# A change to a kernel

A Trainium2 kernel in raw Bass. Each change is traced through the code before it is run; then its result is given, and at the end why.

## The inputs

From the reference program:

~~~python
D_MODEL = 1024
BATCH = 1
SEQ = 256
DEPTH = 2
GRID_W = 64
CTX_LEN = 256
CONV_CH = 256
CONV_WIDTH = 31
NAT_HEADS = 4
NAT_HEAD_DIM = 64
NAT_W = NAT_HEADS * NAT_HEAD_DIM
NAT_KH = 8
NAT_KW = 16
FNET_GROUPS = 4
FNET_GROUP_DIM = 64
FNET_W = FNET_GROUPS * FNET_GROUP_DIM
GQA_Q_HEADS = 8
GQA_KV_HEADS = 2
GQA_HEAD_DIM = 64
GQA_Q_W = GQA_Q_HEADS * GQA_HEAD_DIM
GQA_KV_W = GQA_KV_HEADS * GQA_HEAD_DIM
GQA_WINDOW = 128
GQA_BLOCK = 128
ROPE_BASE = 10000.0
PEER_HEADS = 8
PEER_N_KEYS = 128
PEER_N_EXPERTS = PEER_N_KEYS * PEER_N_KEYS
PEER_TOPK = 16
PEER_D_KEY = 256
PEER_CHUNK = 128
N_BRANCH = 4
LN_EPS = 1e-5
NEG_INF = -1e30
DEEPNORM_ALPHA = (2 * DEPTH) ** 0.25
DEEPNORM_BETA = (8 * DEPTH) ** -0.25
IN_SIZES = (2 * CONV_CH, NAT_W, NAT_W, NAT_W, FNET_W, GQA_Q_W, GQA_KV_W, GQA_KV_W, N_BRANCH * D_MODEL)
IN_TOTAL = sum(IN_SIZES)
kernel_name = "hybrid_parallel_branch_peer_diffusion_block"
_drawn_inputs = setup_inputs
def setup_inputs(seed: int = 0) -> dict:
    key = jax.random.key(seed)
    ks = jax.random.split(key, 28)
    f32 = jnp.float32
    D = D_MODEL
    L = DEPTH
    def nrm(k, shape, s):
        return jax.random.normal(k, shape, f32) * s
    return {
        "x": nrm(ks[0], (BATCH, SEQ, D), 1.0),
        "c": nrm(ks[1], (BATCH, D), 1.0),
        "ctx": nrm(ks[2], (BATCH, CTX_LEN, D), 1.0),
        "c_ctx": nrm(ks[3], (D,), 1.0),
        "w_ada": nrm(ks[4], (L, D, 6 * D), D ** -0.5),
        "b_ada": nrm(ks[5], (L, 6 * D), 0.01),
        "w_in": nrm(ks[6], (L, D, IN_TOTAL), D ** -0.5),
        "b_in": nrm(ks[7], (L, IN_TOTAL), 0.01),
        "conv_w": nrm(ks[8], (L, CONV_WIDTH, CONV_CH), CONV_WIDTH ** -0.5),
        "conv_b": nrm(ks[9], (L, CONV_CH), 0.01),
        "conv_ln_g": 1.0 + nrm(ks[10], (L, CONV_CH), 0.1),
        "conv_ln_b": nrm(ks[11], (L, CONV_CH), 0.01),
        "nat_rpb": nrm(ks[12], (L, NAT_HEADS, 2 * NAT_KH - 1, 2 * NAT_KW - 1), 0.1),
        "gqa_sink": nrm(ks[13], (L, GQA_Q_HEADS), 1.0),
        "w_branch_a": nrm(ks[14], (L, CONV_CH, D), CONV_CH ** -0.5),
        "w_branch_b": nrm(ks[15], (L, NAT_W, D), NAT_W ** -0.5),
        "w_branch_c": nrm(ks[16], (L, FNET_W, D), FNET_W ** -0.5),
        "w_branch_d": nrm(ks[17], (L, GQA_Q_W, D), GQA_Q_W ** -0.5),
        "w_out": nrm(ks[18], (L, D, D), D ** -0.5 * DEEPNORM_BETA),
        "ln1_g": 1.0 + nrm(ks[19], (L, D), 0.1),
        "ln1_b": nrm(ks[20], (L, D), 0.01),
        "peer_wq": nrm(ks[21], (L, D, PEER_HEADS * PEER_D_KEY), D ** -0.5),
        "peer_k1": nrm(ks[22], (L, PEER_HEADS, PEER_N_KEYS, PEER_D_KEY // 2), (PEER_D_KEY // 2) ** -0.5),
        "peer_k2": nrm(ks[23], (L, PEER_HEADS, PEER_N_KEYS, PEER_D_KEY // 2), (PEER_D_KEY // 2) ** -0.5),
        "peer_u": nrm(ks[24], (L, PEER_N_EXPERTS, D), D ** -0.5),
        "peer_v": nrm(ks[25], (L, PEER_N_EXPERTS, D), DEEPNORM_BETA),
        "ln2_g": 1.0 + nrm(ks[26], (L, D), 0.1),
        "ln2_b": nrm(ks[27], (L, D), 0.01),
    }
def setup_inputs(seed=0):
    import zlib
    import numpy as np
    out = dict(_drawn_inputs(seed))
    spreads = {}
    factors = {'b_in': 4.754,
     'conv_b': 16.24,
     'conv_ln_b': 22.208,
     'nat_rpb': 5.342,
     'gqa_sink': 8.0,
     'ln2_b': 2.857}
    for name, (base, spread) in spreads.items():
        noise = np.random.default_rng([zlib.crc32(name.encode()), seed]).standard_normal(out[name].shape)
        drawn = base * np.exp(spread * noise) if base else spread * noise
        out[name] = __import__('jax').numpy.asarray(drawn.astype(out[name].dtype))
    for name, factor in factors.items():
        out[name] = (out[name] * factor).astype(out[name].dtype)
    return out
~~~

## The kernel

This version passes the check below. Parts that the changes do not touch are left out, as marked.

~~~python
import concourse.bass as bass
from concourse import mybir
from contextlib import ExitStack
F32 = mybir.dt.float32
BF16 = mybir.dt.bfloat16
U32 = mybir.dt.uint32
ALU = mybir.AluOpType
ACT = mybir.ActivationFunctionType
AX = mybir.AxisListType.X
D = 1024
P = 128
TOK = 256
TT = TOK // P
KD = D // P
# ... lines 15 to 24 left out
HEADS, TOPK, NKEY = 8, 16, 128
# ... lines 26 to 32 left out
C_NV, C_GQ, C_GK, C_GV, C_GATE = 8, 12, 16, 17, 18
# ... lines 34 to 41 left out
TILE = 2 * D
# ... lines 43 to 51 left out
    def __init__(self, layer, stream, units, own, tiles=tuple(range(TT)), weights=None):
        self.l, self.s, self.units, self.own, self.tiles, self.weights = layer, stream, units, own, tiles, weights
# ... lines 54 to 57 left out
        self.l, self.s, self.f, self.front, self.early, self.apart = layer, stream, f, front, early, apart
# ... lines 59 to 80 left out
SCRIPT = [("ada", 0, 0, 4), ("norm", KV0), ("ada", 0, 4, 8), ("norm", FL0), ("front", KV0), ("front", FL0),
          ("back", BL0),
          ("norm", FC0), ("front", FC0), ("back", BC0),
          ("after", 0, 0, SLACK), ("residual", LAT0, 0), ("after", 0, 1, SLACK), ("residual", LAT0, 1),
          ("norm", FL1), ("front", FL1), ("early", BL1),
          ("after", 1, 0, SLACK), ("residual", CTX0, 0), ("norm", KV1A), ("front", KV1A),
          ("after", 1, 1, 0), ("residual", CTX0, 1),
          ("norm", KV1B), ("front", KV1B), ("back", BL1),
          ("after", 2, 0, SLACK), ("residual", LAT1, 0), ("after", 2, 1, 0), ("residual", LAT1, 1)]
SHARE = {"ada": 1.0, "ln": 1.5, "unit": 0.9, "fft": 0.9, "rope": 1.2, "job": 2.0, "conv": 1.3, "gate": 1.1, "out": 0.9,
         "sum": 1.5, "rows": 2.5, "wq": 0.95, "sel": 2.5, "res": 2.0,
# ... lines 92 to 94 left out
class Weave:
# ... lines 96 to 100 left out
    def run(self, parts, experts, tile_ready=None):
        credit = 0.0
        for what, *args in SCRIPT:
# ... lines 104 to 121 left out
            if what == "residual":
# ... lines 123 to 126 left out
    def add(self, ins):
        self.n += 1
        ins.then_inc(self.sem, 1)
        return ins
    def wait(self):
        self.eng.wait_ge(self.sem, self.n)
    def link(self, ins):
        self.add(ins)
        self.wait()
def attention_jobs():
    return [(br, c, qt) for br, pairs in ((0, NAT_H // 2), (1, GQA_H // 2)) for c in range(pairs) for qt in range(TT)]
JOBS = attention_jobs()
NORM_COUNTS = dict(stat=1, std=1, xn=TT)
TURN_COUNTS = dict(xnT=TT, u_ready=TT)
LN_COUNTS = {**NORM_COUNTS, **TURN_COUNTS}
CONV_COUNTS = dict(conv_done=1, cmean=1, csq=1, cvar=1, cstd=1, cnorm=1, ya=1)
# ... lines 143 to 153 stand in the diff
    if r.own:
        n["unit"] += 6
        n["unit_act"] += 6
        if r.s == 0:
            n.update(ropemm=1, roped=1)
    return n
def build(nc, x, ctx, ccols, cols_c, w_ada, w_rows, w_in, w_gate, w_out, w_q, w_key, b_in, nat_bias, gqa_sink, peer_uv0, peer_uv1,
          ident_c, wave_c, band_c, iota_c, strip_c, out):
    es = ExitStack()
    with es:
# ... lines 164 to 167 left out
        def part(of, at, shape, dt=F32):
# ... lines 169 to 182 left out
        scratch = sb("scratch", [P, TT, D])
        W = sb("W", [P, NW, SLOT])
        X = sb("X", [P, 2, TT, D])
# ... lines 186 to 196 left out
        ident = sb("ident", [P, P])
# ... lines 198 to 208 left out
        gT = sb("gT", [P, 2, TOK])
        eT = sb("eT", [P, 2, TOK], U32)
# ... lines 211 to 218 left out
        mv = sb("mv", [P, TT, 2])
        sd = sb("sd", [P, TT])
# ... lines 221 to 234 left out
        scr = scratch[:, :, :].rearrange("p t d -> p (t d)")
# ... lines 236 to 256 left out
        isel_a = part(mix, 2 * TILE - 2 * HEADS * TOPK, [2, HEADS * TOPK])
# ... lines 258 to 271 left out
        ts = part(small, 1024, [HEADS, TOPK])
# ... lines 273 to 279 left out
        PS = es.enter_context(nc.psum_tensor("PS", [P, 8 * 512], F32))
        kept_gates = nc.dram_tensor("kept_gates", [KD, P, KEPT * TOK], F32, kind="Internal").ap()
        xrows = nc.dram_tensor("xrows", [3, TT, 2, GRP, NR, 3, D // 2], BF16, kind="Internal").ap()
        def bank(i, a=0, b=512):
            return PS[:, i * 512 + a:i * 512 + b]
        def two(i):
            return PS[:, i * 512:(i + 2) * 512]
# ... lines 287 to 320 left out
            def at(self, n, v):
                return v + self.base.get(n, 0)
        at_of = {}
# ... lines 324 to 361 left out
        def y_of(f, tt):
            return ysb[:, :] if tt == 0 else scratch[:, 1, :] if f == CTX0 else y_second
# ... lines 364 to 374 left out
        def _(sp):
# ... lines 376 to 400 left out
            def ada(l, lo, hi):
                for i in range(lo, hi):
                    wtile(ada_p, i + 1, w_ada[i])
                    if l == 0 and i == 2:
                        sp.dma_start(X[:, 1], ctx[0].rearrange("(t p) d -> p t d", p=P)).then_inc(x_land[1], 16)
                    if l == 0 and i == 7:
                        layer_rows(0)
                        sp.dma_start(X[:, 0], x[0].rearrange("(t p) d -> p t d", p=P)).then_inc(x_land[0], 16)
# ... lines 409 to 439 left out
            def back(b):
# ... lines 441 to 459 left out
                    wtile(a["wo"], a.at("wo", 2 * t + 2), w_out[l, t])
# ... lines 461 to 468 left out
                for t in range(8):
                    wtile(a["wo"], a.at("wo", KD + 2 * t + 2), w_q[l, t])
                    if t == 2:
                        sp.wait_ge(a["xnT"], a.at("xnT", TT))
                        sp.dma_start(scr, w_key[l]).then_inc(a["kT_land"], 16)
            def early(b):
                a, before = at_of["early", b], at_of["back", BC0]
                sp.wait_ge(before["sel_s"], before.at("sel_s", 2 * TT))
# ... lines 477 to 480 left out
            def residual(f, tt):
                if f == LAT1:
                    a = at_of["residual", f]
                    sp.wait_ge(a["x_new"], a.at("x_new", tt + 1))
                    sp.dma_start(out[0, tt * P:(tt + 1) * P], X[:, 0, tt, :]).then_inc(out_s, 16)
# ... lines 486 to 493 left out
        def _(pool):
# ... lines 495 to 531 left out
            def front(r):
                for tt in r.tiles:
                    yield "ln"
                if r.own:
                    taps[r] = convolve(r)
                for n in range(len(r.units)):
                    for half in range(2):
                        yield "unit"
                        if r.own and n >= 5:
                            next(taps[r], None)
                if r is FL1:
                    yield "sel"
                    yield TILE_READY
                if r.own:
# ... lines 546 to 567 left out
            def back(b):
# ... lines 569 to 582 left out
                if b.apart:
# ... lines 584 to 586 left out
                    for q in range(8):
                        yield "sel"
# ... lines 589 to 600 left out
                for q in range(8):
                    yield "sel"
                yield TILE_READY
            def residual(f, tt):
                for q in range(3):
                    yield "res"
            weave = woven["pool"] = Weave()
            asked = [0]
            def ask(n):
                q, n = n // TOK, n % TOK
                f = ORDER[q]
# ... lines 612 to 618 stand in the diff
                if whole >= SLOTS:
                    pool.wait_ge(weighed, (whole - SLOTS) // GRP + 1)
                if b.apart and n < SLOTS:
                    pool.wait_ge(a["wo"], a.at("wo", KD + 16 + 2 * n + 2))
                t = token(n // GRP, n % GRP)
                slot, _ = slot_of(q, n)
                pool.indirect_dma_start(ring[:, slot, :], None, (peer_uv0, peer_uv1)[b.l],
                                        bass.IndirectOffsetOnAxis(eT[:, f % 2, t:t + 1], 0)).then_inc(expert_land[slot], 16)
# ... lines 627 to 634 left out
            weave.run(dict(ada=ada, norm=norm, front=front, early=early, back=back, residual=residual), experts(), ask_ahead)
        @block.tensor
        def _(pe):
# ... lines 638 to 670 left out
            def transposes(a, normed, tiles=tuple(range(TT))):
                for n, tt in enumerate(tiles):
                    pe.wait_ge(normed["xn"], normed.at("xn", n + 1))
                    for k in range(KD):
                        last = T.transpose(bank(2 + 2 * tt + k // 4, (k % 4) * P, (k % 4 + 1) * P),
                                           scratch[:, tt, k * P:(k + 1) * P], ident[:, :])
                    last.then_inc(a["xnT"], 1)
                    yield "ln"
            def row(at, col):
                for k in range(KD):
                    last = T.matmul(bank(at + k // 4, (k % 4) * P, (k % 4 + 1) * P),
                                    col[:, k:k + 1].to_broadcast([P, P]), ident[:, :], start=True, stop=True)
                return last
            front_slots = {}
            def front(r):
                a = at_of["front", r]
# ... lines 687 to 689 left out
                yield from transposes(a, at_of["norm", r], r.tiles)
# ... lines 691 to 721 left out
                if r is FL1:
                    b = at_of["back", BC0]
                    pe.wait_ge(b["sel"], b.at("sel", TT))
                    T.transpose(bank(5, 0, P), isel_s[:, 0, :], ident[:, :])
                    T.transpose(bank(5, P, 2 * P), ts[:, :, :].rearrange("p h k -> p (h k)"), ident[:, :])\
                        .then_inc(b["selT"], 1)
                    pe.wait_ge(b["sel_s"], b.at("sel_s", 2 * TT))
# ... lines 729 to 830 left out
            def turned(at, src):
                for k in range(KD):
                    last = T.transpose(bank(at + k // 4, (k % 4) * P, (k % 4 + 1) * P), src(k), ident[:, :])
                return last
            def apart(b, a):
# ... lines 836 to 838 left out
                row(4, cols[:, l, R_L1:R_L1 + KD]).then_inc(a["rowp"], 1)
                row(6, cols[:, l, R_L1 + KD:R_L1 + 2 * KD]).then_inc(a["rowp"], 1)
                pe.wait_ge(a["xn"], a.at("xn", 1))
                turned(2, lambda k: scratch[:, 0, k * P:(k + 1) * P]).then_inc(a["xnT"], 1)
# ... lines 843 to 845 left out
                keys = part(W[:, arrived(), :], 0, [SEG, NKEY])
                def unit(tt, u):
# ... lines 848 to 850 left out
                    if n >= 2:
                        pe.wait_ge(a["wo_s"], a.at("wo_s", KD + n - 1))
# ... lines 853 to 856 left out
                    last.then_inc(a["wo"], 1)
                def scores(tt, c):
                    n = 4 * tt + c
                    pe.wait_ge(a["wo_s"], a.at("wo_s", KD + 16 * tt + 4 * c + 4))
                    if n == 0:
                        pe.wait_ge(a["x_mid"], a.at("x_mid", TT))
# ... lines 863 to 868 left out
                for u in range(16):
# ... lines 870 to 872 left out
                    if u == 6:
                        pe.wait_ge(a["xn"], a.at("xn", TT))
                        pe.wait_ge(a["xread"], a.at("xread", 1))
                        turned(0, lambda k: scratch[:, 1, k * P:(k + 1) * P]).then_inc(a["xnT"], 1)
                for u in range(16):
                    unit(1, u)
                    if u == 0:
# ... lines 880 to 892 stand in the diff
                pe.wait_ge(a["sc_s"], a.at("sc_s", 8))
                for q in range(8):
                    if q == 7:
                        pe.wait_ge(a["sel"], a.at("sel", TT))
                        T.transpose(bank(5, 0, P), isel[:, 0, :], ident[:, :])
                        T.transpose(bank(5, P, 2 * P), ts[:, :, :].rearrange("p h k -> p (h k)"), ident[:, :])\
                            .then_inc(a["selT"], 1)
                        pe.wait_ge(a["sel_s"], a.at("sel_s", 2 * TT))
                    yield "sel"
# ... lines 902 to 904 left out
            def back(b):
                a, l, s = at_of["back", b], b.l, b.s
# ... lines 907 to 969 left out
                for n in range(KD):
                    if n % 2 == 0:
                        slot = arrived()
                    if n >= 4:
                        pe.wait_ge(a["wo_s"], a.at("wo_s", n - 3))
# ... lines 975 to 979 left out
                    last.then_inc(a["wo"], 1)
                    yield "out"
                pe.wait_ge(a["wo_s"], a.at("wo_s", KD))
# ... lines 983 to 991 left out
                for q in range(2):
                    pe.wait_ge(a["rsum"], a.at("rsum", q + 1))
                    row(2 + 2 * q, cols[:, l, R_L1 + q * KD:R_L1 + (q + 1) * KD]).then_inc(a["rowp"], 1)
                yield "sum"
                yield "sum"
                pe.wait_ge(a["x_mid"], a.at("x_mid", TT))
# ... lines 998 to 1005 left out
                for u in range(21):
                    if u < 16:
# ... lines 1008 to 1011 left out
                        if u >= 2:
                            pe.wait_ge(a["wo_s"], a.at("wo_s", KD + u - 1))
# ... lines 1014 to 1019 left out
                        last.then_inc(a["wo"], 1)
                    else:
                        yield "wq"
                    if u >= 4 and (u % 4 == 1 and u < 16 or u == 16):
                        c = (u - 1) // 4 - 1 if u < 16 else 3
                        pe.wait_ge(a["wo_s"], a.at("wo_s", KD + 4 * c + 4))
                        if c == 0:
                            pe.wait_ge(a["kT_land"], a.at("kT_land", 16))
# ... lines 1028 to 1037 left out
                for q in range(8):
                    if q == 7:
                        pe.wait_ge(a["sel"], a.at("sel", 1))
                        T.transpose(bank(4, 0, P), isel[:, 0, :], ident[:, :])
                        T.transpose(bank(4, P, 2 * P), ts[:, :, :].rearrange("p h k -> p (h k)"), ident[:, :])\
                            .then_inc(a["selT"], 1)
                        pe.wait_ge(a["sel_s"], a.at("sel_s", 2))
                    yield "sel"
                yield TILE_READY
            def residual(f, tt):
                a = at_of["residual", f]
                l, s = OF[f].l, OF[f].s
                r0, r1, r2 = row_banks(f, tt)
# ... lines 1051 to 1054 left out
                row(r1, cols[:, l, R_L2:R_L2 + KD]).then_inc(a["rows2"], 1)
                yield "res"
                pe.wait_ge(a["y_mixed"], a.at("y_mixed", tt + 1))
                if r2 == r1:
                    pe.wait_ge(a["y_scaled"], a.at("y_scaled", tt + 1))
                row(r2, cols[:, l, R_L2 + KD:R_L2 + 2 * KD]).then_inc(a["rows2"], 1)
                pe.wait_ge(a["x_new"], a.at("x_new", tt + 1))
                yield "res"
            def experts():
                for q, f in enumerate(ORDER):
# ... lines 1065 to 1079 left out
                    for n in range(TOK):
                        g, k = n // GRP, n % GRP
                        whole = q * TOK + n
                        if n == 0:
                            pe.wait_ge(a["sel_s"], a.at("sel_s", 2))
# ... lines 1085 to 1111 left out
        def _(act):
            A = nc.scalar.activation
            act.wait_ge(first, 16 * 4)
            act.wait_ge(set_up, 7)
            A(silu_c[:, :, 0:2], cc[:, :, :], ACT.Silu).then_inc(silu_s, 1)
            for s_ in range(2):
                act.wait_ge(crow_p, s_ + 1)
                A(crow[:, s_, :], two(6 * s_), ACT.Copy).then_inc(crow_s, 1)
            def ada_copy(l, i, pb):
# ... lines 1121 to 1123 left out
                A(stage_c[:, i % 2, :], bank(pb, 0, 2 * P), ACT.Copy).then_inc(ada_c, 1)
# ... lines 1125 to 1133 left out
            def spread(a, n, tiles, t0=0):
                act.wait_ge(a["stat"], a.at("stat", n + 1))
                A(sd[:, t0:t0 + tiles], mv[:, t0:t0 + tiles, 1:2].rearrange("p t a -> p (t a)"), ACT.Sqrt, bias=eps[:, 0:1])\
                    .then_inc(a["std"], 1)
# ... lines 1138 to 1150 left out
            def front(r):
# ... lines 1152 to 1179 left out
                for q in range(4):
                    act.wait_ge(a["unit"], a.at("unit", nu + q + 1))
                    A(fs[:, q // 2, q % 2, :], bank(2 + q, 0, TOK), ACT.Copy).then_inc(a["unit_act"], 1)
                    if q % 2:
                        yield "fft"
                for q in range(2):
                    act.wait_ge(a["unit"], a.at("unit", nu + 4 + q + 1))
                    A(yb[:, 4 + q, :], bank(2 + q, 0, TOK), ACT.Copy).then_inc(a["unit_act"], 1)
# ... lines 1188 to 1191 left out
            def conv(a, l):
                yield "conv"
                act.wait_ge(a["cvar"], a.at("cvar", 1))
                A(hstd[:, :], bank(2, TOK, 2 * TOK), ACT.Sqrt, bias=eps[:, 0:1]).then_inc(a["cstd"], 1)
                act.wait_ge(a["cnorm"], a.at("cnorm", 1))
                for q in range(2):
                    last = A(yb[:, q, :], hacc[:, q, :], ACT.Silu, scale=cols[:, l, R_CG + q:R_CG + q + 1],
# ... lines 1199 to 1201 left out
            def gates(a, l):
                for j in range(KD):
                    for g in range(NB):
# ... lines 1205 to 1209 left out
                        A(sg[:, n % 2, :], bank(2 + n % 4, 0, TOK), ACT.Tanh, scale=0.5,
                          bias=cols[:, l, C_GATE + g * KD + j:C_GATE + g * KD + j + 1]).then_inc(a["sig"], 1)
                        yield "gate"
            def early(b):
                a, l = at_of["early", b], b.l
                yield from conv(a, l)
                for n in range(4 * KD):
# ... lines 1217 to 1227 left out
                    A(to, bank(2 + n % 4, 0, TOK), ACT.Tanh, scale=0.5,
# ... lines 1229 to 1238 left out
            def apart(b, a):
# ... lines 1240 to 1245 left out
                def unit(tt, u):
                    n = 16 * tt + u
                    act.wait_ge(a["wo"], a.at("wo", KD + n + 1))
                    A(qT[:, u // 4 % 2, u % 4, tt * P:(tt + 1) * P], bank(2 + u % 2, 0, P), ACT.Copy).then_inc(a["wo_s"], 1)
                def scores(tt, c):
# ... lines 1251 to 1254 left out
                    A(to, bank(4 + c % 2), ACT.Copy).then_inc(a["sc_s"], 1)
# ... lines 1256 to 1258 left out
                spread(a, 0, 1, 0)
                spread(a, 1, 1, 0)
                spread(a, 2, 1, 1)
                act.wait_ge(mod_s, mod_count(l, 1))
                modulate_tile(0)
                spread(a, 3, 1, 1)
# ... lines 1265 to 1270 left out
                    if u == 12:
                        rows_out(0)
                for u in range(16):
                    unit(1, u)
                    if u == 0:
# ... lines 1276 to 1283 stand in the diff
                for q in range(8):
                    if q == 7:
                        chosen(b, a, 1, 5)
                    yield "sel"
                yield TILE_READY
                rows_out(1)
                yield "rows"
            def stored(b, a, tt):
                to, last = xrows[b.f, tt], (GRP - 1) * NR
# ... lines 1293 to 1301 stand in the diff
            def back(b):
                a, l, s = at_of["back", b], b.l, b.s
                w = 2 * TOK if s == 0 else TOK
                def exps(n):
                    br, c, qt = JOBS[n]
                    q, ex = n % 3, exp_of(s, n)
                    act.wait_ge(a["sm"], a.at("sm", n + 1))
                    for e in range(2):
                        last = A(ex[:, e, :], ex[:, e, :], ACT.Exp, bias=st[:, q, 4 + e:5 + e],
                                 accum_out=st[:, q, 6 + e:7 + e])
                    if br:
                        last = A(st[:, q, 8:10], st[:, q, 8:10], ACT.Exp)
                    last.then_inc(a["exp"], 1)
                def probs(n):
# ... lines 1316 to 1318 left out
                    if s == 0:
                        A(PT[:, 0:w], bank(4), ACT.Copy)
                        A(PT[:, w:2 * w], bank(0), ACT.Copy).then_inc(a["pts"], 1)
                    else:
                        A(PT[:, 0:2 * w], bank(4), ACT.Copy).then_inc(a["pts"], 1)
                def outputs(n):
                    br, c, qt = JOBS[n]
                    act.wait_ge(a["O"], a.at("O", n + 1))
                    A(yb[:, (2, 6)[br] + c, qt * P:(qt + 1) * P], bank(5, 0, P), ACT.Copy).then_inc(a["y"], 1)
# ... lines 1328 to 1342 left out
                for n in range(KD):
                    yield "out"
                    act.wait_ge(a["wo"], a.at("wo", n + 1))
                    A(oT[:, n, :], bank(2 + n % 4, 0, TOK), ACT.Copy, scale=mod[:, l, s, 16 + n:17 + n])\
                        .then_inc(a["wo_s"], 1)
                    yield "out"
                if b.apart:
                    yield from apart(b, a)
                    return
                for q in range(4):
                    if q == 2:
                        spread(a, 0, TT)
# ... lines 1355 to 1358 left out
                for u in range(21):
                    yield "wq"
                    if u < 16:
                        act.wait_ge(a["wo"], a.at("wo", KD + u + 1))
                        A(qT[:, u // 4 % 2, u % 4, :], bank(2 + u % 2, 0, TOK), ACT.Copy).then_inc(a["wo_s"], 1)
# ... lines 1364 to 1367 left out
                    if u >= 4 and (u % 4 == 1 and u < 16 or u == 16):
# ... lines 1369 to 1371 left out
                        for tt in range(TT):
                            act.wait_ge(a["sc_ps"], a.at("sc_ps", 2 * c + tt + 1))
                            A(segs[:, c % 2, tt, :], bank(4 + tt), ACT.Copy).then_inc(a["sc_s"], 1)
                    yield "wq"
                for q in range(8):
                    if q == 7:
                        chosen(b, a, 0, 4)
                    yield "sel"
                yield TILE_READY
            def residual(f, tt):
                a = at_of["residual", f]
# ... lines 1383 to 1386 left out
            def experts():
                for q, f in enumerate(ORDER):
# ... lines 1389 to 1396 left out
                    for n in range(TOK):
# ... lines 1398 to 1403 left out
                        if k == GRP - 1:
                            act.wait_ge(summed, q * NG + g + 1)
                            A(ge[:, g % 2, :], hdot[:, g % 2, :], ACT.Gelu).then_inc(gelu_s, 1)
                            if g + 2 < NG:
                                x_rows(g + 2)
                            if g % NR == NR - 1:
                                tt = g // NR
                                act.wait_ge(weighed, q * NG + g + 1)
                                if q:
                                    r = at_of["residual", ORDER[q - 1]]
                                    act.wait_ge(r["x_new"], r.at("x_new", tt + 1))
# ... lines 1415 to 1417 left out
                                A(y_of(f, tt), two(6), ACT.Copy).then_inc(y_out, 1)
# ... lines 1419 to 1422 left out
        def _(dve):
# ... lines 1424 to 1436 left out
            def spread(a, n, tiles, t0=0):
                dve.wait_ge(a["std"], a.at("std", n + 1))
                ch.link(V.reciprocal(sd[:, t0:t0 + tiles], sd[:, t0:t0 + tiles]))
            def normalised(dst, src, t):
                return V.tensor_scalar(dst, src, mv[:, t, 0:1], sd[:, t:t + 1], ALU.subtract, ALU.mult)
            def normed_rows(a, s, turn, tiles=tuple(range(TT))):
                stats([X[:, s, tt, :] for tt in tiles], a["stat"], tiles[0])
                spread(a, turn, len(tiles), tiles[0])
                for tt in tiles:
# ... lines 1446 to 1448 left out
                    normalised(scratch[:, tt, :], X[:, s, tt, :], tt).then_inc(a["xn"], 1)
# ... lines 1450 to 1562 left out
            def conv(a):
# ... lines 1564 to 1566 left out
                V.tensor_tensor(hsq[:, :, :], hacc[:, :, :], hacc[:, :, :], ALU.mult).then_inc(a["csq"], 1)
# ... lines 1568 to 1570 left out
                V.tensor_tensor(hacc[:, :, :], hacc[:, :, :], hstd[:, :].unsqueeze(1).to_broadcast([P, 2, TOK]),
                                ALU.mult).then_inc(a["cnorm"], 1)
# ... lines 1573 to 1619 left out
            def merge(a):
                for j in range(KD):
                    kept = W[:, merge_slot[j], 0:KEPT * TOK].rearrange("p (g t) -> p g t", g=KEPT)
                    for m in range(2):
# ... lines 1624 to 1626 left out
                        V.scalar_tensor_tensor(to, kept[:, 1 + m, :], 1.0, bank(2 + n % 4, TOK, 2 * TOK), ALU.add, ALU.mult)\
# ... lines 1628 to 1635 left out
            def back(b):
                a, l, s = at_of["back", b], b.l, b.s
# ... lines 1638 to 1641 left out
                def bounded(n):
# ... lines 1643 to 1659 left out
                    if br:
                        of_c = sink[:, c:GQA_H:GQA_H // 2]
                        ch.link(V.tensor_tensor(st[:, q, 2:4], st[:, q, 2:4], of_c, ALU.max))
                        ch.link(V.tensor_scalar(st[:, q, 4:6], st[:, q, 2:4], -1.0, None, ALU.mult))
                        V.tensor_tensor(st[:, q, 8:10], of_c, st[:, q, 4:6], ALU.add).then_inc(a["sm"], 1)
                    else:
                        V.tensor_scalar(st[:, q, 4:6], st[:, q, 2:4], -1.0, None, ALU.mult).then_inc(a["sm"], 1)
                def normed(n):
# ... lines 1668 to 1675 left out
                    for e in range(2):
                        last = V.tensor_scalar(stage_c[:, d, e * P:(e + 1) * P], ident[:, :], st[:, q, 10 + e:11 + e], None,
                                               ALU.mult)
# ... lines 1679 to 1701 left out
                if b.apart:
                    yield from apart(b, a)
                    return
                for tt in range(TT):
                    dve.wait_ge(a["resT"], a.at("resT", tt + 1))
                    V.scalar_tensor_tensor(scratch[:, tt, :], X[:, s, tt, :], ALPHA, two(2 + 2 * tt), ALU.mult, ALU.add)\
                        .then_inc(a["rsum"], 1)
# ... lines 1709 to 1721 stand in the diff
                for tt in range(TT):
                    rows_ = two(2 + 2 * tt)
                    dve.wait_ge(a["urow"], a.at("urow", tt + 1))
                    ch.link(V.tensor_copy(xs[:, tt, 0, :], rows_))
                    V.tensor_tensor(xtmp, rows_, xs[:, tt, 0, :], ALU.subtract).then_inc(a["xread"], 1)
                    dve.wait_ge(a["xread"], a.at("xread", tt + 1))
                    ch.link(V.tensor_copy(xs[:, tt, 1, :], xtmp))
                    ch.link(V.tensor_tensor(xtmp, xtmp, xs[:, tt, 1, :], ALU.subtract))
# ... lines 1730 to 1732 left out
                for u in range(21):
                    yield "wq"
                    if u >= 5:
# ... lines 1736 to 1738 left out
                        top16([(v16[:, tt * SEG + g, :], i16[:, tt * SEG + g, :],
                                segs[:, c % 2, tt, (g % 4) * NKEY:(g % 4 + 1) * NKEY], rest[:, tt, :]) for tt in range(TT)])
# ... lines 1741 to 1745 left out
            def second_selection():
                a, f = at_of["back", BC0], at_of["front", FL1]
                dve.wait_ge(f["xnT"], f.at("xnT", TT))
                dve.wait_ge(a["selT"], a.at("selT", 1))
                candidates(1, 0, HEADS, cand_s)
                for q in range(4):
                    top16([(ts[:, g, :], pos[:, g, :], cand_s[:, g, :], cand_rest_s[:, g % 2, :]) for g in (2 * q, 2 * q + 1)])
# ... lines 1753 to 1760 left out
                joined(isel_s)
            def selection(a, tt, index):
                candidates(tt, 0, HEADS, cand)
                for q in range(4):
                    top16([(ts[:, g, :], pos[:, g, :], cand[:, g, :], cand_rest[:, g, :]) for g in (2 * q, 2 * q + 1)])
                    yield "sel"
                bounded_pairs(a)
                decoded(0, HEADS, dec)
                yield "sel"
                for e in range(2):
                    picked(tt, 0, HEADS, e, hot, index)
                    if e == 0:
                        yield "sel"
                joined(index)
                yield "sel"
                weighted(a, tt)
                yield "sel"
# ... lines 1778 to 1788 left out
            def decoded(h0, nh, dec):
# ... lines 1790 to 1794 left out
                ch.add(V.tensor_scalar(dec[:, 1, :], dec[:, 0, :], float(PAIR_C), -float(PAIR_C), ALU.max, ALU.add))
                ch.add(V.tensor_copy(dec[:, 2, :], ab[:, 1, m0:m1]))
                ch.link(V.tensor_scalar(dec[:, 3, :], dec[:, 0, :], 8.0, 8.0, ALU.is_ge, ALU.mult))
                ch.add(V.tensor_single_scalar(ab[:, 0, m0:m1], ab[:, 0, m0:m1], 3, ALU.logical_shift_right))
                ch.add(V.scalar_tensor_tensor(dec[:, 4, :], dec[:, 0, :], float(PAIR_C), dec[:, 2, :],
                                              ALU.is_lt, ALU.mult))
                ch.link(V.scalar_tensor_tensor(dec[:, 5, :], dec[:, 0, :], float(PAIR_B), dec[:, 3, :],
                                               ALU.is_lt, ALU.mult))
                ch.add(V.tensor_tensor(abf[:, 0, m0:m1], ab[:, 0, m0:m1], dec[:, 1, :], ALU.add))
                ch.link(V.tensor_tensor(abf[:, 1, m0:m1], dec[:, 4, :], dec[:, 5, :], ALU.add))
            def picked(tt, h0, nh, e, hot, index):
# ... lines 1806 to 1811 left out
                ch.link(V.tensor_tensor(one4, one4, iv[:, :, e, :].unsqueeze(2).to_broadcast([P, nh, TOPK, TOPK]), ALU.mult))
                ch.link(V.reduce_sum(index[:, e, m0:m1], one, AX))
            def joined(index):
                ch.link(V.scalar_tensor_tensor(index[:, 0, :], index[:, 0, :], float(NKEY), index[:, 1, :],
                                               ALU.mult, ALU.add))
            def bounded_pairs(a):
                ch.link(V.tensor_copy(hsum[:, 0, :], ts[:, :, 0:1].rearrange("p h k -> p (h k)")))
                V.tensor_tensor(ts[:, :, :], ts[:, :, :], hsum[:, 0, :].unsqueeze(2).to_broadcast([P, HEADS, TOPK]),
                                ALU.subtract).then_inc(a["tsub"], 1)
            def weighted(a, tt):
                dve.wait_ge(a["texp"], a.at("texp", tt + 1))
                ch.link(V.reduce_sum(hsum[:, 1, :], ts[:, :, :], AX))
                ch.link(V.reciprocal(hsum[:, 1, :], hsum[:, 1, :]))
                V.tensor_tensor(ts[:, :, :], ts[:, :, :], hsum[:, 1, :].unsqueeze(2).to_broadcast([P, HEADS, TOPK]),
                                ALU.mult).then_inc(a["sel"], 1)
            def apart(b, a):
                s = b.s
                def summed_row(tt):
                    dve.wait_ge(a["resT"], a.at("resT", tt + 1))
# ... lines 1831 to 1842 stand in the diff
                    spread(a, 2 * tt + 1, 1, tt)
                    normalised(scratch[:, tt, :], X[:, s, tt, :], tt).then_inc(a["xn"], 1)
                def split(tt):
                    rows_, spare = (two(2), xtmp) if tt else (two(0), scratch[:, 0, :])
                    dve.wait_ge(a["urow"], a.at("urow", tt + 1))
                    ch.link(V.tensor_copy(xs[:, tt, 0, :], rows_))
                    V.tensor_tensor(spare, rows_, xs[:, tt, 0, :], ALU.subtract).then_inc(a["xread"], 1)
                    dve.wait_ge(a["xread"], a.at("xread", tt + 1))
                    ch.link(V.tensor_copy(xs[:, tt, 1, :], spare))
                    ch.link(V.tensor_tensor(spare, spare, xs[:, tt, 1, :], ALU.subtract))
# ... lines 1853 to 1856 left out
                stats([scratch[:, 0, :]], a["stat"], 0)
# ... lines 1858 to 1860 left out
                stats([scratch[:, 1, :]], a["stat"], 1)
# ... lines 1862 to 1867 left out
                for c in range(4):
                    dve.wait_ge(a["sc_s"], a.at("sc_s", c + 1))
                    for g in (4 * c, 4 * c + 2):
                        top16([(v16[:, g + e, :], i16[:, g + e, :], segs_a[:, c % 2, (g % 4 + e) * NKEY:(g % 4 + e + 1) * NKEY],
                                rest_a[:, e, :]) for e in range(2)])
                    dve.sem_inc(a["top"], 1)
                    candidates(0, 2 * c, 2, cand_a[:, 2 * c:2 * c + 2, :])
                    top16([(ts[:, h, :], pos[:, h, :], cand_a[:, h, :], cand_rest_a[:, h % 2, :]) for h in (2 * c, 2 * c + 1)])
                bounded_pairs(a)
                ch.link(V.tensor_copy(i16f[:, 0:SEG, :], i16[:, 0:SEG, :]))
                decoded(0, HEADS, dec_a)
# ... lines 1879 to 1885 stand in the diff
                    if q % 2 == 0:
                        dve.wait_ge(a["sc_s"], a.at("sc_s", 4 + q // 2 + 1))
                    top16([(v16[:, SEG + 2 * q + e, :], i16[:, SEG + 2 * q + e, :], segs_b[:, 2 * q + e, :], rest_a[:, e, :])
                           for e in range(2)])
                    yield "late"
                dve.wait_ge(a["selT"], a.at("selT", 1))
# ... lines 1892 to 1895 left out
            def residual(f, tt):
                a = at_of["residual", f]
                l, s = OF[f].l, OF[f].s
                q = ORDER.index(f)
                dve.wait_ge(y_out, 2 * q + tt + 1)
                dve.wait_ge(a["rows2"], a.at("rows2", 3 * tt + 1))
                r0, r1, r2 = row_banks(f, tt)
                ch.link(V.tensor_tensor(y_of(f, tt), y_of(f, tt), two(r0), ALU.mult))
                V.scalar_tensor_tensor(y_of(f, tt), X[:, s, tt, :], ALPHA, y_of(f, tt), ALU.mult, ALU.add)\
                    .then_inc(a["y_mixed"], 1)
# ... lines 1906 to 1919 stand in the diff
                for q, f in enumerate(ORDER):
                    for n in range(TOK):
                        g, k = n // GRP, n % GRP
                        slot, landed = slot_of(q, n)
                        dve.wait_ge(expert_land[slot], landed)
                        for h in range(2):
                            u_half = ring[:, slot, h * 512:(h + 1) * 512]
                            dve.wait_ge(xb_s, 2 * (q * TOK + n) + h + 1)
                            V.tensor_tensor_reduce(out=u_half, in0=u_half, in1=bank(x_bank(q, n) + h), scale=1.0, scalar=0.0,
                                                   op0=ALU.mult, op1=ALU.add, accum_out=hcol[:, g % 2, k, h:h + 1])\
                                .then_inc(dotted, 1)
                        if k == GRP - 1:
# ... lines 1932 to 1937 left out
                            V.tensor_tensor(zcol[:, g % 2, :, NR - 1:NR].rearrange("p k a -> p (k a)"), ge[:, g % 2, :],
                                            gT[:, f % 2, at:at + (GRP - 1) * NR + 1:NR], ALU.mult).then_inc(w_s, 1)
# ... lines 1940 to 1942 left out
            for l in range(DEPTH):
                ch.add(V.tensor_scalar(qcols[:, l, 0:2], cols[:, l, 4:6], SCALE, None, ALU.mult))
                ch.add(V.tensor_scalar(qcols[:, l, 2:6], cols[:, l, R_GQ:R_GQ + 4], SCALE, None, ALU.mult))
                ch.add(V.tensor_scalar(cols[:, l, C_GATE:R_ADA], cols[:, l, C_GATE:R_ADA], 0.5, None, ALU.mult))
            ch.wait()
            woven["dve"] = Weave()
            woven["dve"].run(dict(ada=ada, norm=norm, front=front, early=early, back=back, residual=residual), experts())
# ... lines 1950 to 1956 left out
    both = np.stack([np.cos(w), np.sin(w)])
# ... lines 1958 to 1989 left out
def laid_out(inputs):
# ... lines 1991 to 2004 left out
    for l in range(DEPTH):
# ... lines 2006 to 2008 left out
        own = np.concatenate([w[:, 0:C_GQ * P], gq, w[:, C_GK * P:C_GATE * P]], axis=1)
# ... lines 2010 to 2034 left out
    both = np.concatenate([inputs["c"], inputs["c_ctx"][None]], axis=0)
# ... lines 2036 to 2054 left out
~~~

## The check

Each version is built for the chip and then run in the instruction-level simulator with its race detector on. The run must end, and the outputs must be finite and agree with the reference within bounds. A version can fail by a data race, a semaphore race, a deadlock, NaN or inf, wrong values, a read of memory that it has not written, or a refusal by the build. The simulator fills memory that was never written with NaN and refuses most reads of bytes that still belong to an earlier tile.

## Change 1, to the kernel above

~~~diff
--- before.py
+++ after.py
@@ -143,11 +143,11 @@
 EARLY_COUNTS = dict(CONV_COUNTS, gate=32, sig=32, half=2 * KD, part=KD)
 BACK_COUNTS = dict(S=12, sm=12, exp=12, pn=12, ptp=12, pts=12, O=12, y=12, gate=32, merged=32, macc=KD, wo=24, wo_s=24, resT=TT, rsum=TT, rowp=2,
                    x_mid=TT, urow=TT, xread=TT, xsplit=TT, xs0=48, xs1=48, kT_land=16, sc_ps=8, sc_s=8, top=4, tsub=TT,
-                   texp=TT, sel=TT, selT=TT, sel_s=2 * TT, **{**LN_COUNTS, "stat": 2, "std": 2})
+                   texp=TT, sel=TT, selT=TT, sel_s=2 * TT, idx=0, idxT=0, **{**LN_COUNTS, "stat": 2, "std": 2})
 RES_COUNTS = dict(stat=1, std=1, rows2=3, y_mixed=1, y_scaled=1, x_new=1)
 def back_counts(b):
     n = {**BACK_COUNTS, "gate": 16, "merged": 16} if b.early else {**BACK_COUNTS, **CONV_COUNTS, "sig": 32}
-    return {**n, "wo": KD + 32, "wo_s": KD + 32, "stat": 4, "std": 4, "kT_land": 0} if b.apart else n
+    return {**n, "wo": KD + 32, "wo_s": KD + 32, "stat": 4, "std": 4, "kT_land": 0, "idx": 1, "idxT": 1} if b.apart else n
 def front_counts(r):
     act = sum(u[0] in "TQ" for u in r.units)
     n = dict(xnT=r.nt, u_ready=r.nt, unit=len(r.units), unit_act=act, unit_dve=len(r.units) - act)
@@ -612,7 +612,7 @@
                 b = OF[f]
                 a = at_of["back", b]
                 if n % P == 0:
-                    pool.wait_ge(a["sel_s"], a.at("sel_s", 2 * (n // P) + 2))
+                    pool.wait_ge(a["sel_s"], a.at("sel_s", 2 * (n // P) + 1))
                 whole = q * TOK + n
                 if whole == 0:
                     pool.wait_ge(row_done, len(ROW_TILES))
@@ -880,13 +880,14 @@
                         scores(0, 3)
                     if u and u % 4 == 0:
                         scores(1, u // 4 - 1)
+                pe.wait_ge(a["idx"], a.at("idx", 1))
+                T.transpose(bank(6, 0, P), isel_a[:, 0, :], ident[:, :]).then_inc(a["idxT"], 1)
                 scores(1, 3)
                 pe.wait_ge(a["u_ready"], a.at("u_ready", TT))
                 pe.wait_ge(a["wo_s"], a.at("wo_s", KD + 32))
                 turned(2, lambda k: uT[:, k, P:TOK]).then_inc(a["urow"], 1)
                 pe.wait_ge(a["sel"], a.at("sel", 1))
-                T.transpose(bank(6, 0, P), isel_a[:, 0, :], ident[:, :])
-                T.transpose(bank(6, P, 2 * P), ts[:, :, :].rearrange("p h k -> p (h k)"), ident[:, :]).then_inc(a["selT"], 1)
+                T.transpose(bank(7, 0, P), ts[:, :, :].rearrange("p h k -> p (h k)"), ident[:, :]).then_inc(a["selT"], 1)
                 yield TILE_READY
                 for q in range(LATE):
                     yield "late"
@@ -1276,8 +1277,13 @@
                         scores(0, 3)
                     if u and u % 4 == 0:
                         scores(1, u // 4 - 1)
+                    if u == 8:
+                        exponents(a, 0)
+                act.wait_ge(a["idxT"], a.at("idxT", 1))
+                A(eT[:, b.f % 2, 0:P], bank(6, 0, P), ACT.Copy).then_inc(a["sel_s"], 1)
                 scores(1, 3)
-                chosen(b, a, 0, 6)
+                act.wait_ge(a["selT"], a.at("selT", 1))
+                A(gT[:, b.f % 2, 0:P], bank(7, 0, P), ACT.Copy).then_inc(a["sel_s"], 1)
                 yield TILE_READY
                 for q in range(LATE):
                     yield "late"
@@ -1293,9 +1299,11 @@
                 act.dma_start(to[0].rearrange("k r q d -> (k r) q d"), xs[:, tt, :, 0:D // 2]).then_inc(a[f"xs{tt}"], 16)
                 act.dma_start(to[1, 1:GRP].rearrange("k r q d -> (k r) q d"), xs[0:last, tt, :, D // 2:D]).then_inc(a[f"xs{tt}"], 16)
                 act.dma_start(to[1, 0], xs[last:P, tt, :, D // 2:D]).then_inc(a[f"xs{tt}"], 16)
-            def chosen(b, a, tt, at):
+            def exponents(a, tt):
                 act.wait_ge(a["tsub"], a.at("tsub", tt + 1))
                 A(ts[:, :, :], ts[:, :, :], ACT.Exp).then_inc(a["texp"], 1)
+            def chosen(b, a, tt, at):
+                exponents(a, tt)
                 act.wait_ge(a["selT"], a.at("selT", tt + 1))
                 A(eT[:, b.f % 2, tt * P:(tt + 1) * P], bank(at, 0, P), ACT.Copy).then_inc(a["sel_s"], 1)
                 A(gT[:, b.f % 2, tt * P:(tt + 1) * P], bank(at, P, 2 * P), ACT.Copy).then_inc(a["sel_s"], 1)
@@ -1709,13 +1717,14 @@
                     yield "sum"
                 dve.wait_ge(a["rsum"], a.at("rsum", TT))
                 stats([scratch[:, tt, :] for tt in range(TT)], a["stat"])
+                dve.wait_ge(a["stat"], a.at("stat", 1))
                 spread(a, 0, TT)
                 for tt in range(TT):
-                    ch.link(normalised(scratch[:, tt, :], scratch[:, tt, :], tt))
                     dve.wait_ge(a["rowp"], a.at("rowp", 1))
-                    ch.link(V.tensor_tensor(scratch[:, tt, :], scratch[:, tt, :], two(2), ALU.mult))
+                    ch.link(V.scalar_tensor_tensor(scratch[:, tt, :], scratch[:, tt, :], mv[:, tt, 0:1], two(2), ALU.subtract, ALU.mult))
                     dve.wait_ge(a["rowp"], a.at("rowp", 2))
-                    V.tensor_tensor(X[:, s, tt, :], scratch[:, tt, :], two(4), ALU.add).then_inc(a["x_mid"], 1)
+                    V.scalar_tensor_tensor(X[:, s, tt, :], scratch[:, tt, :], sd[:, tt:tt + 1], two(4), ALU.mult, ALU.add)\
+                        .then_inc(a["x_mid"], 1)
                     dve.wait_ge(a["x_mid"], a.at("x_mid", tt + 1))
                     yield "sum"
                 yield from normed_rows(a, s, 1)
@@ -1831,12 +1840,13 @@
                     V.scalar_tensor_tensor(scratch[:, tt, :], X[:, s, tt, :], ALPHA, two(2 - 2 * tt), ALU.mult, ALU.add)\
                         .then_inc(a["rsum"], 1)
                 def middle(tt):
+                    dve.wait_ge(a["rowp"], a.at("rowp", 1))
+                    dve.wait_ge(a["stat"], a.at("stat", 2 * tt + 1))
+                    ch.add(V.scalar_tensor_tensor(scratch[:, tt, :], scratch[:, tt, :], mv[:, tt, 0:1], two(4), ALU.subtract, ALU.mult))
                     spread(a, 2 * tt, 1, tt)
-                    ch.link(normalised(scratch[:, tt, :], scratch[:, tt, :], tt))
-                    dve.wait_ge(a["rowp"], a.at("rowp", 1))
-                    ch.link(V.tensor_tensor(scratch[:, tt, :], scratch[:, tt, :], two(4), ALU.mult))
                     dve.wait_ge(a["rowp"], a.at("rowp", 2))
-                    V.tensor_tensor(X[:, s, tt, :], scratch[:, tt, :], two(6), ALU.add).then_inc(a["x_mid"], 1)
+                    V.scalar_tensor_tensor(X[:, s, tt, :], scratch[:, tt, :], sd[:, tt:tt + 1], two(6), ALU.mult, ALU.add)\
+                        .then_inc(a["x_mid"], 1)
                     dve.wait_ge(a["x_mid"], a.at("x_mid", tt + 1))
                     stats([X[:, s, tt, :]], a["stat"], tt)
                 def normed(tt):
@@ -1879,7 +1889,8 @@
                 for h0 in (0, HEADS // 2):
                     for e in range(2):
                         picked(0, h0, HEADS // 2, e, hot_a, isel_a)
-                joined(isel_a)
+                V.scalar_tensor_tensor(isel_a[:, 0, :], isel_a[:, 0, :], float(NKEY), isel_a[:, 1, :], ALU.mult, ALU.add)\
+                    .then_inc(a["idx"], 1)
                 weighted(a, 0)
                 yield TILE_READY
                 for q in range(LATE):
@@ -1906,14 +1917,15 @@
                 dve.wait_ge(a["y_mixed"], a.at("y_mixed", tt + 1))
                 yield "res"
                 stats([y_of(f, tt)], a["stat"])
-                spread(at_of["residual", f, tt], 0, 1)
-                ch.link(normalised(y_of(f, tt), y_of(f, tt), 0))
                 yield "res"
+                own = at_of["residual", f, tt]
+                dve.wait_ge(a["stat"], own.at("stat", 1))
                 dve.wait_ge(a["rows2"], a.at("rows2", 3 * tt + 2))
-                V.tensor_tensor(y_of(f, tt), y_of(f, tt), two(r1), ALU.mult).then_inc(a["y_scaled"], 1)
+                V.scalar_tensor_tensor(y_of(f, tt), y_of(f, tt), mv[:, 0, 0:1], two(r1), ALU.subtract, ALU.mult).then_inc(a["y_scaled"], 1)
+                spread(own, 0, 1)
                 dve.wait_ge(a["y_scaled"], a.at("y_scaled", tt + 1))
                 dve.wait_ge(a["rows2"], a.at("rows2", 3 * tt + 3))
-                V.tensor_tensor(X[:, s, tt, :], y_of(f, tt), two(r2), ALU.add).then_inc(a["x_new"], 1)
+                V.scalar_tensor_tensor(X[:, s, tt, :], y_of(f, tt), sd[:, 0:1], two(r2), ALU.mult, ALU.add).then_inc(a["x_new"], 1)
                 dve.wait_ge(a["x_new"], a.at("x_new", tt + 1))
                 yield "res"
             def experts():
~~~

### Trace

1. Diff inventory.
 - Counts: `idx` and `idxT` are 0 in `BACK_COUNTS` and 1 for `b.apart`.
 - Pool `ask`: the wait on `sel_s` drops from 2·(n//P)+2 to 2·(n//P)+1.
 - PE `apart`: `isel_a` goes to bank 6 under `idxT`, before `scores(1, 3)`. `ts` goes to bank 7 under `selT`.
 - ACT `apart`: `exponents(a, 0)` at u == 8, an early `eT` copy and a later `gT` copy. `chosen` is split.
 - DVE `back`, `middle` and `residual`: subtract and gain fuse into one operation, scale by `sd` and bias into another, with waits on `stat`.
 - DVE `apart`: the join now increments `idx`.

2. Counts. In the apart block DVE increments `idx` once and PE increments `idxT` once. `selT` still receives one increment per tile and `sel_s` two, total 4. Other blocks use neither new name and count 0. Two more semaphores are created; the total cannot be formed.

3. Does `sel_s` ≥ 1 mean that `eT` is ready? In apart tile 0, ACT issues `A(eT[:, b.f % 2, 0:P]...)` with the first increment, then the `gT` copy with the second. In `chosen`, `eT` is also first: tile 1 takes 2→3 with `eT` and 3→4 with `gT`. Pool waits for 1 at n = 0 and for 3 at n = 128. Only ACT increments, and the Trainium skill's PSUM page describes ScalarE's queue as strict FIFO. Each value therefore names one copy. ACT's part of the second selection for BC0 is left out.

4. Who now protects `gT`? Formerly `expert_land` implied both copies; at 1 or 3 it no longer does. DVE reads `gT` in the `zcol` product together with `ge`, which ACT writes through Gelu with `gelu_s`. For tile 0, PE has `pe.wait_ge(a["sel_s"], a.at("sel_s", 2))` at n == 0 before its expert work. For tile 1 the copy in `chosen` stands ahead of `yield TILE_READY`, so it precedes the tile-1 Gelu in the ACT queue. The lines holding DVE's wait on Gelu are left out, but the operand `ge` requires it. The kernel relies on a later increment on one engine covering earlier instructions, as `last.then_inc(a["exp"], 1)` does over two activations. The read stays ordered.

5. Do early gathers overwrite bytes still in use? For n < SLOTS, pool also waits for `wo` at KD+16+2n+2: KD+18 at n = 0, KD+32 at n = 7. That guards each slot by the tile-1 unit pair that finished with it. `sel_s` ≥ 1 follows `idxT`, which PE issues after all 16 tile-1 units, so `wo` = KD+32. Only `scores(1, 3)` and the second `turned(2, ...)` are newly outside the guard. They read `keys` in another arrived W slot, and `uT`. The ring's placement is left out, so overlap with the key slot cannot be excluded from the page; the wait formula covers the query-weight tiles, one per slot.

6. Is there a cycle through `idx`? PE finishes units 0..15 of tile 1 and waits for `idx`. DVE needs `sc_s` 1..4 for tile 0, then `bounded_pairs`, `decoded` and `picked`. `scores(0, 3)` must precede `scores(1, 0)` at u = 4, since both count in `sc_s`. ACT at u = 8 waits for `tsub` 1, which needs only `sc_s` 4. Tile-1 scores go to `segs_b` with a place per segment, so DVE need not drain them.

7. Could DVE need the second `urow`, now behind `idx`? A `split(1)` ahead of the c loop would wait for an event behind PE's `scores(1, 3)`, while tile 0's later scores need DVE's `top`; that already hung before the change. From the loop to `weighted(a, 0)` no split is printed, so it comes later. After `idxT`, ACT copies `eT`, then takes `scores(1, 3)`, and PE goes on. `weighted` needs `texp` 1, given at u = 8. No cycle forms.

8. Banks 6 and 7. `row(6, ...)` filled them and DVE's `middle` read them; `scores` at n == 0 makes PE wait for `x_mid` TT first. `scores(1, 3)` uses bank 5 and the second `turned` banks 2 and 3. ACT reads bank 6 while PE writes bank 7, which are different banks. PE's experts wait for `sel_s` 2, past both reads.

9. `isel_a` and `ts`. The last `picked` ends in `ch.link`, so the join reads finished sums. DVE does not wait for `idx` itself, but `weighted` works on `ts` and `hsum`. Before the tile-1 selection DVE waits for `selT` 1, which PE raises after the index transpose. `exponents` follows `tsub`, exactly the dependency the old Exp had, and `weighted` waits for `texp`.

10. `middle`. (x−mean)·gain, then ·rstd + bias equals the old order algebraically. The `stat` values are 2tt+1: 1 for tile 0, 3 for tile 1, matching ACT's turns 0, 1 at t0 = 0 and 2, 3 at t0 = 1. The first operation uses `ch.add`; `spread` then does `ch.link(V.reciprocal(...))`, whose wait counts both. So `scratch` and `sd` are complete before the second operation. Each operation has one PSUM tensor, one SBUF tensor and an SBUF scalar, which the Trainium skill's PSUM page permits. The wait on `x_mid` precedes the next `stats`.

11. Non-apart `back`. It waits for `stat` 1, the reciprocal is linked, and each tile's first operation is linked before its second. `normed_rows` overwrites `mv` and `scratch` only after `x_mid`.

12. `residual`. `own.at("stat", 1)` uses the per-tile base, while `rows2` stays cumulative: 2 and 3 for tt = 0, 5 and 6 for tt = 1. Does the yield between `stats` and the use of `mv` expose it? The weave inserts expert work, whose printed lines write `ring`, `hcol` and `zcol`. When r2 == r1, PE waits for `y_scaled`, raised when the first bank read completes. `spread` awaits ACT, which needs only the `stat` already given. The wait on `y_scaled` then precedes the second operation.

13. Forecast: a pass. The riskiest new access is DVE's tile-1 read of `gT`, which the earlier release of pool no longer orders; the ACT order of `chosen` before Gelu closes it. The remaining doubt is the hidden ring placement and hidden wait lines.

Verdict before the run: it passes the check (chance of passing: 80 in 100).

### Result

The version passed the check. It also gave the right result on a Trainium2 chip.

## Why change 1 passed

A near version failed with a data race:

~~~text
PsumBankConflict: PSUM bank conflict (core 0): PE WRITE(PS) and the earlier Activation READ(PS) both use PSUM bank 6, partitions 0-31, and nothing orders them: the earlier instruction is Activation instruction #242 and engine PE is only synchronized with Activation instructions through #241.
Prior Instruction I-13726 : ACT Activation wait:S[idxT]>=1 out=[dt.uint32@eT_set:[[512, 128], [1, 128]]] in=[dt.float32@PS_set+3072:[[4096, 128], [1, 128]], 0, 1, 0] func=ActivationFunctionType.Copy  update:S[sel_s]++1
[cut]
~~~

From that version to this one:

~~~diff
--- before.py
+++ after.py
@@ -888,5 +888,5 @@
                 turned(2, lambda k: uT[:, k, P:TOK]).then_inc(a["urow"], 1)
                 pe.wait_ge(a["sel"], a.at("sel", 1))
-                T.transpose(bank(6, P, 2 * P), ts[:, :, :].rearrange("p h k -> p (h k)"), ident[:, :]).then_inc(a["selT"], 1)
+                T.transpose(bank(7, 0, P), ts[:, :, :].rearrange("p h k -> p (h k)"), ident[:, :]).then_inc(a["selT"], 1)
                 yield TILE_READY
                 for q in range(LATE):
@@ -1284,5 +1284,5 @@
                 scores(1, 3)
                 act.wait_ge(a["selT"], a.at("selT", 1))
-                A(gT[:, b.f % 2, 0:P], bank(6, P, 2 * P), ACT.Copy).then_inc(a["sel_s"], 1)
+                A(gT[:, b.f % 2, 0:P], bank(7, 0, P), ACT.Copy).then_inc(a["sel_s"], 1)
                 yield TILE_READY
                 for q in range(LATE):
~~~

The split could most easily have broken at PE's second transpose. In the original, both transposes wrote bank 6 before one `selT` increment, and ACT read only after it, so no PE write followed the first read.

Now ACT reads `bank(6, 0, P)` into `eT` after `idxT`, while PE goes on. PE's later waits do not cover that read. `wo_s` at KD + 32 is met by the last unit copy, which is likely ACT #241. `sel` at 1 needs `texp`, raised back at u == 8. ACT #242 is the `eT` copy: the message prints its `idxT` wait and `sel_s` update.

The near version wrote `ts` to `bank(6, P, 2 * P)`. Its columns are disjoint from those read, yet the message reports a conflict on bank 6, partitions 0-31. The write it names is likely this transpose, the PE line that differs. The PSUM skill page gives the rule: TensorE writing and ScalarE reading one bank × quadrant collide whatever the columns.

This version writes and reads `bank(7, 0, P)`. Bank 7's earlier reader, DVE's `two(6)` in `middle`, is covered by PE's `x_mid` wait in `scores`. PE's experts wait for `sel_s` 2, past both copies. This version passed on the simulator and gave the right result on a chip; the near version on a chip is not run.

The trace in hindsight. The forecast was right. Step 8 decided it: it puts ACT's read in bank 6 and PE's write in bank 7, and covers bank 7's old contents by `x_mid` and later use by `sel_s` 2. Step 13 ranked the tile-1 `gT` read as riskiest; the near version failed at the place step 8 closes.

Step 5 has one false sentence: `scores(1, 3)` and the second `turned(2, ...)` are not the only work newly outside the guard, since `weighted`, PE's transpose of `ts` and ACT's `gT` copy also came before `sel_s` 2 and no longer come before the value that pool waits for. 

Step 4 rests on a left-out DVE wait for Gelu, step 5 on the hidden ring placement, step 7 on the unprinted call of `split(1)` and hidden `top` waits. The simulator pass settles these for this schedule; on the chip only a right result is shown.

To carry over. When one handoff of two results in a PSUM bank is split in two, check whether the producer's second write is ordered after the consumer's first read of that bank and quadrant; disjoint columns do not help, so it needs such an order, or another bank or quadrant.
